# A change to a kernel

A Trainium2 kernel in Tile for eight cores. Each change is traced through the code before it is run; then its result is given, and at the end why.

## The inputs

From the reference program:

~~~python
D_MODEL = 1024
BATCH = 1
SEQ = 1024
DEPTH = 1
CHUNK = 64
HEAD_DIM = 64
POOL_WINDOWS = (2, 4, 8, 16)
POOL_WIDTH = D_MODEL // 4
POOL_GROUP = POOL_WIDTH // len(POOL_WINDOWS)
DSA_WIDTH = 3 * D_MODEL // 8
DSA_HEADS = DSA_WIDTH // HEAD_DIM
FOX_WIDTH = 3 * D_MODEL // 8
FOX_HEADS = FOX_WIDTH // HEAD_DIM
MIX_WIDTH = POOL_WIDTH + DSA_WIDTH + FOX_WIDTH
IDX_HEADS = 8
IDX_DIM = 32
DSA_TOPK_MAX = 256
DSA_QBLOCK = 32
FOX_QBLOCK = 128
RMS_EPS = 1e-6
IN_SIZES = (
    POOL_WIDTH, POOL_WIDTH,
    DSA_WIDTH, DSA_WIDTH, DSA_WIDTH, DSA_WIDTH,
    IDX_HEADS * IDX_DIM, IDX_DIM, IDX_HEADS,
    FOX_WIDTH, FOX_WIDTH, FOX_WIDTH, FOX_WIDTH,
    FOX_HEADS,
)
IN_COLS = 2 * POOL_WIDTH + 4 * DSA_WIDTH + IDX_HEADS * IDX_DIM + IDX_DIM + IDX_HEADS + 4 * FOX_WIDTH + FOX_HEADS
kernel_name = 'hybrid_pool_dsa_fox_chunk_causal'
_drawn_inputs = setup_float32
def setup_float32(seed: int = 0) -> dict:
    key = jax.random.key(0)
    ks = jax.random.split(key, 9)
    x = jax.random.normal(ks[0], (BATCH, SEQ, D_MODEL), jnp.float32)
    w_in = jax.random.normal(ks[1], (DEPTH, D_MODEL, IN_COLS), jnp.float32) * D_MODEL ** -0.5
    norm_g = 1.0 + 0.02 * jax.random.normal(ks[2], (DEPTH, D_MODEL), jnp.float32)
    pool_w = jax.random.normal(ks[3], (DEPTH, len(POOL_WINDOWS), POOL_GROUP, POOL_GROUP), jnp.float32) * POOL_GROUP ** -0.5
    pool_scale = 1.0 + 0.1 * jax.random.normal(ks[4], (DEPTH, POOL_WIDTH), jnp.float32)
    fox_bf = 3.0 + 0.5 * jax.random.normal(ks[5], (DEPTH, FOX_HEADS), jnp.float32)
    w_out = jax.random.normal(ks[6], (DEPTH, MIX_WIDTH, D_MODEL), jnp.float32) * MIX_WIDTH ** -0.5
    final_g = 1.0 + 0.02 * jax.random.normal(ks[7], (D_MODEL,), jnp.float32)
    return {'x': x, 'w_in': w_in, 'norm_g': norm_g, 'pool_w': pool_w, 'pool_scale': pool_scale,
            'fox_bf': fox_bf, 'w_out': w_out, 'final_g': final_g}
def setup_float32(seed=0):
    import zlib
    import numpy as np
    out = dict(_drawn_inputs(seed))
    spreads = {}
    factors = {'norm_g': 5.933, 'fox_bf': 4.402, 'final_g': 2.861}
    for name, (base, spread) in spreads.items():
        noise = np.random.default_rng([zlib.crc32(name.encode()), seed]).standard_normal(out[name].shape)
        drawn = base * np.exp(spread * noise) if base else spread * noise
        out[name] = __import__('jax').numpy.asarray(drawn.astype(out[name].dtype))
    for name, factor in factors.items():
        out[name] = (out[name] * factor).astype(out[name].dtype)
    return out
def setup_inputs():
    return {k: jnp.asarray(v).astype(jnp.bfloat16) for k, v in setup_float32(0).items()}
~~~

## The kernel

This version passes the check below.

~~~python
import contextlib
import numpy as np
from concourse import mybir
import concourse.bass as bass
from concourse.libnrt import PhysicalAddress, get_dma_mask_from_physical, logical_to_physical_core_id
F32 = mybir.dt.float32
F16 = mybir.dt.float16
BF = mybir.dt.bfloat16
ALU = mybir.AluOpType
ACT = mybir.ActivationFunctionType
GROUPS = [list(range(8))]
NITER = 9
NEG = -30000.0
def input_shard_spec():
    return {}
def _consts():
    p = np.arange(128)
    g, i = p // 16, p % 16
    lim = np.zeros((8, 128, 8), np.float32)
    pool = np.zeros((8, 128, 8, 128), np.float16)
    for c in range(8):
        pos = 128 * g + 16 * c + i
        n = (pos // 64 + 1) * 64
        n2 = 128 * (g + 1)
        lim[c, :, 0] = pos
        lim[c, :, 1] = n
        lim[c, :, 2] = 1024.0 / n2
        nn = np.maximum(n, 257).astype(np.float64)
        hi = np.sqrt(np.maximum(n2 - 256, 0) / 256.0) + 0.02
        lo = -np.sqrt(np.maximum(n2 / (nn - 255) - 1, 0)) - 0.02
        lo = np.where(n > 256, lo, -1.0)
        hi = np.where(n > 256, hi, 1.0)
        lim[c, :, 3] = 1 - 1024.0 / n2
        lim[c, :, 2] = 1024.0 / n2 * (hi - lo) ** 2
        lim[c, :, 4] = (n - 1) * 2.0 ** 97
        lim[c, :, 5] = -1024.0 / n2
        lim[c, :, 6] = -lo / (hi - lo)
        lim[c, :, 7] = np.where(n > 256, 3e38, -1e29)
        hpos = 128 * g + 16 * ((c + 7) % 8) + i
        for wi, wd in enumerate((2, 4, 8, 16)):
            cnt = np.minimum(pos + 1, wd).astype(np.float64)
            for s in range(2):
                src = pos if s == 0 else hpos
                d = pos[None, :] - src[:, None]
                m = ((d >= 0) & (d < wd) & (src[:, None] >= 0)) / cnt[None, :]
                if s == 1:
                    m = m * (src[:, None] // 16 == pos[None, :] // 16 - 1)
                else:
                    m = m * (src[:, None] // 16 == pos[None, :] // 16) - np.eye(128)
                pool[c, :, s * 4 + wi, :] = m
    cst = np.zeros((128, 408), np.float32)
    q2 = np.arange(128)
    cst[:, 0:128] = np.eye(128)
    cst[:, 128:256] = (q2[:, None] % 16 == (np.arange(128) // 8)[None, :])
    cst[:, 256:384] = (q2[:, None] <= q2[None, :])
    cst[:, 384:392] = (q2[:, None] // 16 == np.arange(8)[None, :])
    cst[:, 392:408] = (q2[:, None] // 8 == np.arange(16)[None, :])
    return lim, pool, cst
def kernel(tc, ins, outs):
    nc = tc.nc
    x, w_in, norm_g, pool_w = ins["x"], ins["w_in"], ins["norm_g"], ins["pool_w"]
    pool_scale, fox_bf, w_out, final_g = ins["pool_scale"], ins["fox_bf"], ins["w_out"], ins["final_g"]
    out = outs[0]
    lim_t, pool_t, cst_t = _consts()
    lim_d = nc.inline_tensor(lim_t, name="limtab")
    pool_d = nc.inline_tensor(pool_t, name="pooltab")
    one_d = nc.inline_tensor(np.ones((1, 6144), np.float16), name="onetab")
    cst_d = nc.inline_tensor(cst_t.astype(mybir.dt.np(BF)), name="csttab")
    pid = nc.sync.partition_id()
    wv = w_in[0].rearrange("(k p) c -> p k c", p=128)
    ENG = mybir.EngineType
    with contextlib.ExitStack() as es:
        sb = es.enter_context(tc.sbuf_pool(name="sb", bufs=1))
        wk = es.enter_context(tc.sbuf_pool(name="wk", bufs=2))
        ps = es.enter_context(tc.psum_pool(name="ps", bufs=2))
        es.enter_context(tc.manual_schedule())
        def T(shape, dt, name, tag=None):
            if tag:
                return sb.tile(shape, dt, name=name, tag=tag)
            return sb.tile(shape, dt, name=name)
        def big():
            return ps.tile([128, 1024], F32, name="big", tag="big", bufs=3)
        def small(shape=(128, 512), dt=F32):
            return ps.tile(list(shape), dt, name="small", tag="small", bufs=2)
        mm = nc.tensor.matmul
        dma = nc.sync.dma_start
        vec, act, pl = nc.vector, nc.scalar, nc.gpsimd
        def later(inst, after):
            tc.add_manual_dep(inst.ins, after.ins.name, mybir.DependencyInfo(mybir.DependencyClass.Sync, mybir.DependencyReason.DATA), reason="later")
        nb_ = [0]
        def bcast(dst, src, **kw):
            o = kw.pop("view", dst)
            sem = ag.sems[nb_[0]]
            nb_[0] += 1
            ag.remote_dma_broadcast_einops(o, src, remote_sem=sem, **kw)
            t = ag.last_trigger
            ag.wait_inc(sem, 16, acquire=[dst])
            return t
        ROWS = dict(repeat="R (g i) f -> S (R i) g f", sizes=dict(i=16))
        HV = [slice(0, 4), slice(4, 8)]
        H2 = [slice(0, 512), slice(512, 1024)]
        cst = T([128, 408], BF, "cst")
        act.dma_start(out=cst[:], in_=cst_d[:, :])
        g8 = T([8, 128], BF, "g8")
        act.dma_start(out=g8[:], in_=norm_g[0].rearrange("(k p) -> k p", k=8))
        act.preload_act_table_set("natural_log_exp_and_others")
        xo = T([128, 1024], BF, "xo")
        dma(out=xo[:], in_=x[0].rearrange("(g c i) d -> c g i d", g=8, c=8)[bass.ds(pid, 1), :, :, :].rearrange("o g i d -> (o g) i d"))
        lim = T([128, 8], F32, "lim")
        dma(out=lim[:], in_=lim_d[bass.ds(pid, 1), :, :].rearrange("o p t -> (o p) t"))
        widx = T([128, 8, 296], BF, "widx", tag="s_e")
        dma(out=widx[:], in_=wv[:, :, 2048:2344])
        wff = T([128, 8, 6], BF, "wff")
        dma(out=wff[:], in_=wv[:, :, 3880:3886])
        bfB = T([128, 6], BF, "bfB")
        dma(out=bfB[:], in_=fox_bf[0:1, :].broadcast_to([128, 6]))
        wk_ = [T([128, 8, 384], BF, "wk%d" % a, tag="t_wk%d" % a) for a in range(2)]
        wv_ = [None, T([128, 8, 384], BF, "wv1", tag="t_wv1")]
        wq_ = [T([128, 8, 384], BF, "wq%d" % a, tag="t_wq%d" % a) for a in range(2)]
        wg_ = [T([128, 8, 384], BF, "wg%d" % a) for a in range(2)]
        wp = T([128, 8, 512], BF, "wp")
        Qa = [T([67, 6, 128], F16, "QaF"), T([65, 6, 128], F16, "QaD")]
        Kg = [T([67, 128, 6, 8], F16, "KgF", tag="t_kg"), T([65, 128, 6, 8], F16, "KgD")]
        Vg = [T([128, 8, 390], F16, "VgF"), T([128, 8, 390], F16, "VgD")]
        ikg = T([96, 8, 128], F16, "ikg")
        lfg = T([128, 8, 6], F32, "lfg")
        pvg = T([128, 8, 256], F16, "pvg")
        agc = tc.collective(
            replica_groups=GROUPS, sems=7,
            shared_outs=[ikg[:], lfg[:], Kg[0][0:64], Vg[0][:], Kg[1][0:64], Vg[1][:], pvg[:]])
        ag = agc.__enter__()
        dma(out=wk_[0][:], in_=wv[:, :, 2728:3112])
        dma(out=wq_[0][:], in_=wv[:, :, 2344:2728])
        dma(out=Kg[0][64:65].rearrange("o m h g -> o (m h g)"), in_=one_d[:, :])
        def const(v, name):
            t = T([128, 1], F32, name)
            vec.memset(t[:], v)
            return t
        tiny, one1, mhalf = const(1e-20, "tiny"), const(1.0, "one1"), const(-0.5, "mhalf")
        th = const(0.5, "th")
        wrm = T([128, 512], F16, "wrm")
        vec.memset(wrm[:], 0.0)
        L = T([128, 1152], F16, "L")
        key = T([128, 1024], F32, "key", tag="s_c")
        pl.iota(key[:], pattern=[[1, 1024]], base=0, channel_multiplier=0, allow_small_or_imprecise_dtypes=True)
        key8 = T([128, 8], F32, "key8")
        pl.tensor_copy(key8[:], key[:, 0:8])
        on32 = T([128, 128], F32, "on32")
        pl.memset(on32[:], 1.0)
        on16 = T([128, 128], F16, "on16")
        pl.memset(on16[:], 1.0)
        kneg = T([128, 1024], F32, "kneg", tag="s_d")
        vec.tensor_scalar(out=kneg[:], in0=key[:], scalar1=-1e-6, scalar2=None, op0=ALU.mult)
        kbig = T([128, 1024], F32, "kbig", tag="t_wv0")
        vec.tensor_scalar(out=kbig[:], in0=key[:], scalar1=-(2.0 ** 97), scalar2=None, op0=ALU.mult)
        idb = cst[:, 0:128]
        idn = T([128, 128], F16, "idn")
        pl.tensor_copy(idn[:], idb)
        id32 = T([128, 128], F32, "id32")
        pl.tensor_copy(id32[:], idb)
        sel = T([128, 24], F32, "sel")
        pl.tensor_copy(sel[:], cst[:, 384:408])
        pl.memset(L[:].bitcast(F32), 0.0)
        vos = [T([128, 6, 65], F16, "vo%d" % a) for a in range(2)]
        for a in range(2):
            pl.memset(vos[a][:, :, 64:65], 1.0)
        psc_ = ps.tile([128, 1024], F32, name="score", tag="big", bufs=3)
        def warm(n):
            for _ in range(n):
                mm(psc_[:, 0:512], wrm[:, 0:128], wrm[:], start=True, stop=True)
        warm(7)
        junkA = T([128, 1024], BF, "junkA")
        def rstd(xt, name):
            ss = T([128, 1], F32, "ss" + name)
            act.activation(out=junkA[:], in_=xt, func=ACT.Square, scale=1.0 / 32, accum_out=ss[:])
            r = T([128, 1], F32, "r" + name)
            pl.tensor_scalar(out=ss[:], in0=ss[:], scalar1=1e-6, scalar2=None, op0=ALU.add)
            pl.tensor_tensor(out=r[:], in0=ss[:], in1=mhalf[:], op=ALU.pow)
            return r
        gT = T([128, 8], F32, "gT")
        pg = small([128, 8], BF)
        nc.tensor.transpose(pg[:], g8[:], cst[0:8, 0:8])
        vec.tensor_copy(gT[:], pg[:])
        pxs = [small([128, 4, 128], BF) for a in range(2)]
        for k in range(8):
            nc.tensor.transpose(pxs[k // 4][:, k % 4, :], xo[:, 128 * k:128 * k + 128], idb)
        warm(2)
        xg = T([128, 8, 128], F32, "xg", tag="s_f")
        hb = T([128, 8, 128], BF, "hb")
        lb = T([128, 8, 128], BF, "lb")
        for s in HV:
            vec.tensor_tensor(out=xg[:, s, :], in0=pxs[s.start // 4][:], in1=gT[:, s, None].broadcast_to([128, 4, 128]), op=ALU.mult)
        ro = rstd(xo[:], "o")
        dg = T([128, 128], F32, "dg")
        pl.tensor_scalar(out=dg[:], in0=id32[:], scalar1=ro[:], scalar2=None, op0=ALU.mult)
        for s in HV:
            act.copy(hb[:, s, :], xg[:, s, :])
            vec.tensor_tensor(out=lb[:, s, :], in0=xg[:, s, :], in1=hb[:, s, :], op=ALU.subtract)
        maskC = T([128, 1024], F16, "maskC")
        vec.tensor_scalar(out=maskC[:], in0=key[:], scalar1=lim[:, 0:1], scalar2=NEG, op0=ALU.is_gt, op1=ALU.mult)
        pl.memset(Qa[0][64:67], -1.0)
        pl.memset(Qa[0][64:65].bitcast(F32), 0.0)
        pi = big()
        for k in range(8):
            mm(pi[:, 0:296], hb[:, k, :], widx[:, k, :], start=(k == 0), stop=False)
        prb = small()
        mm(prb[:, 0:128], on32[:], dg[:], start=True, stop=True)
        for k in range(8):
            mm(pi[:, 0:296], lb[:, k, :], widx[:, k, :], start=False, stop=(k == 7))
        warm(3)
        rB = T([128, 128], F32, "rB")
        act.copy(rB[:], prb[:, 0:128])
        hT = T([128, 8, 128], F16, "hT")
        for s in HV:
            vec.tensor_tensor(out=hT[:, s, :], in0=xg[:, s, :], in1=rB[:, None, :].broadcast_to([128, 4, 128]), op=ALU.mult)
        zi = T([128, 296], F32, "zi")
        act.activation(out=zi[:, 256:296], in_=pi[:, 256:296], func=ACT.Copy, scale=ro[:])
        ziop = act.activation(out=zi[:, 0:256], in_=pi[:, 0:256], func=ACT.Copy, scale=ro[:])
        k3 = T([128, 96], F16, "k3")
        vec.tensor_copy(k3[:].rearrange("p (t d) -> p t d", d=32)[:, 0:3:2, :], zi[:, None, 256:288].broadcast_to([128, 2, 32]))
        vec.tensor_tensor(out=k3[:, 32:64], in0=zi[:, 256:288], in1=k3[:, 0:32], op=ALU.subtract)
        pk = small([96, 128], F16)
        nc.tensor.transpose(pk[:], k3[:], idn[:])
        k3T = T([96, 128], F16, "k3T")
        k3op = vec.tensor_copy(k3T[:], pk[:])
        bcast(ikg[:], k3T[:], repeat="R p f -> S p R f")
        pff = small()
        for k in range(8):
            mm(pff[:, 0:6], hT[:, k, :], wff[:, k, :], start=(k == 0), stop=(k == 7))
        iqv = zi[:, 0:256].rearrange("p (h d) -> p h d", h=8)
        q3 = T([128, 8, 96], F16, "q3")
        act.copy(q3[:, :, 32:64], iqv)
        u = T([128, 6], F32, "u")
        vec.tensor_tensor(out=u[:], in0=pff[:, 0:6], in1=bfB[:], op=ALU.add)
        vec.tensor_copy(q3[:, :, 0:32], iqv)
        vec.tensor_tensor(out=q3[:, :, 64:96], in0=iqv, in1=q3[:, :, 0:32], op=ALU.subtract)
        A = T([128, 16, 8], F32, "A")
        pl.tensor_tensor(
            out=A[:], in0=cst[:, 128:256].rearrange("p (q h) -> p q h", h=8),
            in1=zi[:, None, 288:296].broadcast_to([128, 16, 8]), op=ALU.mult)
        ua = T([128, 6], F32, "ua")
        act.activation(out=ua[:], in_=u[:], func=ACT.Abs)
        act.activation(out=ua[:], in_=ua[:], func=ACT.Exp, scale=-1.0)
        act.activation(out=ua[:], in_=ua[:], func=ACT.Ln, bias=one1[:])
        addm = T([128, 1024], F32, "addm")
        lf = T([128, 6], F32, "lf")
        lfop = vec.scalar_tensor_tensor(out=lf[:], in0=u[:], scalar=0.0, in1=ua[:], op0=ALU.min, op1=ALU.subtract)
        bcast(lfg[:], lf[:], **ROWS)
        vec.scalar_tensor_tensor(out=addm[:], in0=kbig[:], scalar=lim[:, 4:5], in1=kneg[:], op0=ALU.add, op1=ALU.min)
        wv_[0] = T([128, 8, 384], BF, "wv0", tag="t_wv0")
        def proj_T(w3, pt, ts=range(3)):
            for t in ts:
                for k in range(8):
                    mm(pt[:, 128 * t:128 * t + 128], w3[:, k, 128 * t:128 * t + 128], hT[:, k, :], start=(k == 0), stop=(k == 7))
        def k_evac(a, pt, cp):
            kT = T([64, 16, 6, 8], F16, "kT%d" % a)
            v = pt[:, 0:384].rearrange("p (t g i) -> p t g i", t=3, i=16)
            d = kT[:].rearrange("p i (t two) g -> p two t g i", two=2)
            cp(d[:, 0], v[0:64])
            op = cp(d[:, 1], v[64:128])
            return op, (Kg[a][0:64], kT[:].rearrange("p i h g -> p (i h g)"), dict(view=Kg[a][0:64].rearrange("p (r i) h g -> p r (i h g)", r=8), repeat="R p f -> S p R f"))
        def v_mm(a, pv):
            for k in range(8):
                mm(pv[:, 0:384], hT[:, k, :], wv_[a][:, k, :], start=(k == 0), stop=(k == 7))
        def v_evac(a, pv):
            op = act.copy(vos[a][:, :, 0:64], pv[:, 0:384].rearrange("p (h d) -> p h d", d=64))
            return op, (Vg[a][:], vos[a][:].rearrange("p h d -> p (h d)"), ROWS)
        def q_evac(a, pt, sc_):
            v = pt[:, 0:384].rearrange("p (t q) -> p t q", q=128)
            d = Qa[a][0:64].rearrange("p (t two) q -> p two t q", two=2)
            for j in range(2):
                act.activation(out=d[:, j], in_=v[64 * j:64 * j + 64], func=ACT.Copy, scale=sc_)
        pkq = psc_[:, 512:1024]
        proj_T(wk_[0], pkq, ts=[0, 1])
        pq = small([96, 8, 128], F16)
        for h in range(8):
            nc.tensor.transpose(pq[:, h, :], q3[:, h, :], idn[:])
        plw = small()
        mm(plw[:, 0:8], A[:].rearrange("p q h -> p (q h)"), sel[:, 0:8], start=True, stop=True)
        proj_T(wk_[0], pkq, ts=[2])
        iqT = T([96, 128, 8], F16, "iqT", tag="t_iqT")
        act.copy(iqT[:, 64:128, :].rearrange("p q h -> p h q"), pq[:, :, 64:128])
        act.copy(iqT[:, 0:64, :].rearrange("p q h -> p h q"), pq[:, :, 0:64])
        iwc = T([128, 8], F32, "iwc")
        vec.tensor_copy(iwc[:], plw[:, 0:8])
        vec.tensor_tensor(
            out=L[:].rearrange("p (g c) -> p g c", c=144)[:, :, 0:16],
            in0=sel[:, None, 8:24].broadcast_to([128, 8, 16]), in1=iwc[:, :, None].broadcast_to([128, 8, 16]), op=ALU.mult)
        k0op, (d_, s_, kw_) = k_evac(0, pkq, vec.tensor_copy)
        bcast(d_, s_, **kw_)
        later(dma(out=wv_[0][:], in_=wv[:, :, 3112:3496]), k0op)
        dma(out=wk_[1][:, 0:4], in_=wv[:, 0:4, 896:1280])
        PTs = [T([128, 8, 128], F16, "PT%d" % j) for j in range(3)]
        for t in PTs:
            pl.memset(t[:, 4:8, 0:64], 0.0)
        l16 = T([128, 2, 48], F16, "l16")
        lgv = lfg[:].rearrange("p g h -> p (g h)")
        pl.tensor_copy(l16[:, 0], lgv)
        pl.tensor_tensor(out=l16[:, 1], in0=lgv, in1=l16[:, 0], op=ALU.subtract)
        Rs = {}
        pds = {}
        def dots(g):
            n = 128 * (g + 1)
            pd = big() if g >= 4 else small()
            for h0 in range(0, n, 512):
                m = min(512, n - h0)
                rhs = ikg[:].rearrange("p r (g i) -> p g r i", i=16)[:, h0 // 128:(h0 + m) // 128]
                mm(pd[:, h0:h0 + m], iqT[:, 16 * g:16 * g + 16, :].rearrange("p q h -> p (q h)"), rhs, start=True, stop=True)
            pds[g] = pd
        def relu(g):
            n = 128 * (g + 1)
            if g >= 4:
                R = wk.tile([128, 1024], F16, name="R", tag="R", bufs=4)
            else:
                R = wk.tile([128, 512], F16, name="Rl", tag="Rl", bufs=3)
            if g % 2 == 1 or g == 0:
                act.activation(out=R[:, 0:n], in_=pds[g][:, 0:n], func=ACT.Relu)
            else:
                vec.tensor_scalar(out=R[:, 0:n], in0=pds[g][:, 0:n], scalar1=0.0, scalar2=None, op0=ALU.max)
            Rs[g] = R
        def score(g):
            n = 128 * (g + 1)
            for h0 in range(0, n, 512):
                m = min(512, n - h0)
                mm(psc_[:, h0:h0 + m], L[:, 128 * g:128 * g + 128], Rs[g][:, h0:h0 + m], start=(g == 7), stop=(g == (0 if h0 == 0 else 4)))
        def dr(*gs):
            for g in gs:
                dots(g)
            for g in gs:
                relu(g)
        dr(7, 6, 3, 2)
        dots(5)
        relu(5)
        score(7)
        dots(4)
        relu(4)
        dr(1, 0)
        score(6)
        score(3)
        score(5)
        score(2)
        score(1)
        score(4)
        score(0)
        pf = small()
        for j in range(2):
            mm(pf[:, 0:48], cst[:, 256:384], l16[:, j, :], start=(j == 0), stop=False)
        for j in range(2):
            for g in range(7):
                mm(pf[:, 6 * g + 6:48], on16[:], l16[:, j, None, 6 * g:6 * g + 6].broadcast_to([128, 7 - g, 6]), start=False, stop=(j == 1 and g == 6))
        Fc = T([128, 48], F32, "Fc")
        F16t = T([128, 2, 48], F16, "F16t")
        act.copy(Fc[:].rearrange("p (h g) -> p h g", h=6), pf[:, 0:48].rearrange("p (g h) -> p h g", h=6))
        pl.tensor_copy(F16t[:, 0, :], Fc[:])
        pl.tensor_tensor(out=F16t[:, 1, :], in0=Fc[:], in1=F16t[:, 0, :], op=ALU.subtract)
        for a in range(2):
            dma(out=Kg[0][65 + a:66 + a].rearrange("o m h g -> o m (h g)"), in_=F16t[:, a, :])
        dma(out=wk_[1][:, 4:8], in_=wv[:, 4:8, 896:1280])
        act.preload_act_table_set("exp_and_others")
        pq0 = small()
        proj_T(wq_[0], pq0)
        bst = T([128, 2, 6], F32, "bst")
        mv = T([128, 2], F32, "mv")
        sc = T([128, 1024], F32, "sc", tag="s_d")
        u16 = T([128, 1024], F16, "u16")
        m2, va, rs, nb = (T([128, 1], F32, n) for n in ("m2", "va", "rs", "nb"))
        vec.bn_stats(out=bst[:, 1, :], in_=psc_[:, 512:1024])
        vec.bn_stats(out=bst[:, 0, :], in_=psc_[:, 0:512])
        vec.bn_aggr(out=mv[:], in_=bst[:])
        vec.scalar_tensor_tensor(out=m2[:], in0=mv[:, 0:1], scalar=lim[:, 3:4], in1=mv[:, 0:1], op0=ALU.mult, op1=ALU.mult)
        vec.scalar_tensor_tensor(out=va[:], in0=m2[:], scalar=mv[:, 1:2], in1=tiny[:], op0=ALU.add, op1=ALU.max)
        vec.tensor_scalar(out=va[:], in0=va[:], scalar1=lim[:, 2:3], scalar2=None, op0=ALU.mult)
        vec.tensor_scalar(out=nb[:], in0=mv[:, 0:1], scalar1=lim[:, 5:6], scalar2=None, op0=ALU.mult)
        pl.tensor_tensor(out=rs[:], in0=va[:], in1=mhalf[:], op=ALU.pow)
        pl.tensor_scalar(out=nb[:], in0=rs[:], scalar1=nb[:], scalar2=lim[:, 6:7], op0=ALU.mult, op1=ALU.add)
        for c in (H2[1], H2[0]):
            vec.tensor_tensor(out=sc[:, c], in0=psc_[:, c], in1=addm[:, c], op=ALU.add)
        dma(out=wv_[1][:], in_=wv[:, :, 1280:1664])
        dma(out=wq_[1][:], in_=wv[:, :, 512:896])
        q_evac(0, pq0, 0.125)
        ptab = T([128, 8, 128], F16, "ptab")
        pw = T([64, 4, 64], BF, "pw")
        psc = T([64, 256], BF, "psc")
        gF = T([128, 1024], BF, "gF")
        mixed = T([128, 1024], F16, "mixed")
        G = T([128, 1024], F16, "G")
        mx = T([128, 12], F32, "mx")
        nm16 = T([128, 12], F16, "nm16")
        junkS = T([128, 1024], BF, "junkS")
        junk16 = T([128, 1024], F16, "junk16")
        def max_S(a, h, mask=None):
            pS = big()
            kk = 67 if a == 0 else 64
            for hf in range(2):
                rhs = Kg[a][0:kk, :, h, 4 * hf:4 * hf + 4].rearrange("p m g -> p g m")
                mm(pS[:, 512 * hf:512 * hf + 512], Qa[a][0:kk, h, :], rhs, start=True, stop=mask is None)
                if mask is not None:
                    mm(pS[:, 512 * hf:512 * hf + 512], idn[:], mask[:, 512 * hf:512 * hf + 512], start=False, stop=True)
            return pS
        S16s = {}
        def fox_S(h):
            on_pool = h == 3
            pS = max_S(0, h, None if on_pool else maskC)
            S16s[h] = wk.tile([128, 1024], F16, name="S16", tag="R", bufs=4)
            act.copy(S16s[h][:], pS[:])
            if on_pool:
                pl.tensor_tensor(out=S16s[h][:], in0=S16s[h][:], in1=maskC[:], op=ALU.add)
        def fox_max(h):
            vec.tensor_scalar(out=junk16[:], in0=S16s[h][:], scalar1=1.0, scalar2=-60000.0, op0=ALU.mult, op1=ALU.max, accum_out=mx[:, h:h + 1])
        Sm = {}
        Ps = {}
        def dsa_max(h, pS):
            Sm[h] = T([128, 1024], F32, "Sm%d" % h, tag=("s_f", "s_c", "s_e")[h % 3])
            vec.tensor_tensor_reduce(out=Sm[h][:], in0=pS[:], in1=maskD[:], op0=ALU.add, op1=ALU.min, scale=1.0, scalar=1e30, accum_out=mx[:, 6 + h:7 + h])
        def dsa_E(h, parts=1):
            Ps[h] = wk.tile([128, 1024], F16, name="P", tag="R", bufs=4)
            for c in ([slice(0, 1024)] if parts == 1 else H2):
                act.activation(out=Ps[h][:, c], in_=Sm[h][:, c], func=ACT.Exp, scale=-1.0, bias=mx[:, 6 + h:7 + h])
        def dsa_T(h, pT, k0, k1):
            for kb in range(k0, k1):
                q0 = 0 if kb < 4 else 64
                nc.tensor.transpose(pT[:, kb, q0:128], Ps[h][q0:128, 128 * kb:128 * kb + 128], idn[q0:128, q0:128])
        def dsa_ev(pt, pT, k0, cp):
            q0 = 0 if k0 < 4 else 64
            cp(pt[:, k0:k0 + 4, q0:128], pT[:, k0:k0 + 4, q0:128])
        def negmax(a, h0, n, pm):
            j0 = 6 * a + h0
            for j in range(n):
                mm(pm[64:65, 128 * j:128 * j + 128], nm16[:, j0 + j:j0 + j + 1], idn[:], start=True, stop=True)
            act.copy(Qa[a][64:65, h0:h0 + n, :], pm[64:65, 0:128 * n].rearrange("p (h q) -> p h q", q=128))
        def att_S(a, h, mask, pS):
            kk = 67 if a == 0 else 65
            for kb in range(8):
                q0 = 0 if kb < 4 else 64
                o = kb * 128 if kb < 4 else 512 + (kb - 4) * 64
                w = 128 - q0
                mm(pS[:, o:o + w], Kg[a][0:kk, :, h, kb], Qa[a][0:kk, h, q0:128], start=True, stop=False)
                m1 = min(128, 16 * (kb + 1)) if a == 0 else 128
                mm(pS[:, o:o + m1 - q0], mask[:, 128 * kb:128 * kb + 128], idn[:, q0:m1], start=False, stop=True)
        cnt = [0]
        def att_E(pS):
            pt = PTs[cnt[0] % 3]
            cnt[0] += 1
            act.activation(out=pt[:, 0:4, :], in_=pS[:, 0:512].rearrange("p (k q) -> p k q", q=128), func=ACT.Exp)
            act.activation(out=pt[:, 4:8, 64:128], in_=pS[:, 512:768].rearrange("p (k q) -> p k q", q=64), func=ACT.Exp)
            return pt
        def att_V(a, h, pt, po):
            for kb in range(8):
                mm(po[:, 65 * h:65 * h + 65], pt[:, kb, :], Vg[a][:, kb, 65 * h:65 * h + 65], start=(kb == 0), stop=(kb == 7))
        def att_fin(po, c0):
            rv = T([128, 6], F32, "rv%d" % c0)
            pv = po[:, 0:390].rearrange("p (h e) -> p h e", e=65)
            vec.reciprocal(rv[:, :, None], pv[:, :, 64:65])
            o = T([128, 6, 64], F16, "o%d" % c0)
            vec.tensor_tensor(out=o[:], in0=pv[:, :, 0:64], in1=rv[:, :, None].broadcast_to([128, 6, 64]), op=ALU.mult)
            return o
        def gate(o, c0, eng):
            eng.tensor_tensor(out=mixed[:, c0:c0 + 384], in0=o[:].rearrange("p h d -> p (h d)"), in1=G[:, c0:c0 + 384], op=ALU.mult)
        def silu(pz, c0, n):
            gt = T([128, n], F32, "gt%d" % c0)
            gh = T([128, n], F16, "gh%d" % c0)
            act.activation(out=gh[:, 0:n], in_=pz, func=ACT.Copy, scale=0.5)
            act.activation(out=gt[:, 0:n], in_=pz, func=ACT.Tanh, scale=0.5)
            pl.tensor_tensor(out=gt[:, 0:n], in0=gt[:, 0:n], in1=gh[:, 0:n], op=ALU.mult)
            pl.tensor_tensor(out=G[:, c0:c0 + n], in0=gt[:, 0:n], in1=gh[:, 0:n], op=ALU.add)
        def gates(pgz, parts):
            for (o0, n0, wt) in parts:
                for k in range(8):
                    mm(pgz[:, o0:o0 + n0], hT[:, k, :], wt(k), start=(k == 0), stop=(k == 7))
        GA = ((384, 128, lambda k: wg_[1][:, k, 0:128]), (512, 256, lambda k: wg_[1][:, k, 128:384]))
        GB = ((0, 384, lambda k: wg_[0][:, k, :]),)
        def pool_1(pz, o0, c0):
            for k in range(8):
                mm(pz[:, o0:o0 + 256], hT[:, k, :], wp[:, k, c0:c0 + 256], start=(k == 0), stop=(k == 7))
        pvs = T([128, 256], F16, "pvs")
        pvh = T([128, 256], F16, "pvh")
        pws = T([64, 256], F16, "pws")
        def send_pool():
            bcast(pvg[:], pvs[:], repeat="R p f -> S p R f")
            hbk = (pid + 7) % 8
            dma(out=pvh[:], in_=pvg[:, bass.ds(hbk, 1), :].rearrange("p o f -> p (o f)"))
        wo5 = T([128, 3, 1024], BF, "wo5", tag="t_wk0")
        wo0 = T([128, 2, 1024], BF, "wo0", tag="t_wq0")
        wov = w_out[0].rearrange("(k p) c -> p k c", p=128)
        cn = T([128, 1], F32, "cn")
        ta = T([128, 1], F32, "ta")
        pts = {}
        poF = None
        def fox_neg(h0):
            vec.tensor_scalar(out=nm16[:, h0:h0 + 3], in0=mx[:, h0:h0 + 3], scalar1=-1.0, scalar2=None, op0=ALU.mult)
            negmax(0, h0, 3, small())
        def fox_att(h):
            pS = big()
            att_S(0, h, maskC, pS)
            pts[h] = att_E(pS)
        for c in (H2[1], H2[0]):
            act.activation(out=u16[:, c], in_=sc[:, c], func=ACT.Relu, scale=rs[:], bias=nb[:])
        pv0 = small()
        v_mm(0, pv0)
        v0op, (d_, s_, kw_) = v_evac(0, pv0)
        bcast(d_, s_, **kw_)
        fox_S(0)
        fox_S(1)
        pk1 = small()
        proj_T(wk_[1], pk1)
        k1op, (d_, s_, kw_) = k_evac(1, pk1, act.copy)
        bcast(d_, s_, **kw_)
        fox_S(2)
        pv1 = small()
        v_mm(1, pv1)
        v1op, (d_, s_, kw_) = v_evac(1, pv1)
        bcast(d_, s_, **kw_)
        later(dma(out=wp[:], in_=wv[:, :, 0:512]), v1op)
        dma(out=wg_[1][:], in_=wv[:, :, 3496:3880])
        dma(out=ptab[:], in_=pool_d[bass.ds(pid, 1), :, :, :].rearrange("o p s t -> (o p) s t"))
        dma(out=pw[:], in_=pool_w[0].rearrange("g c d -> c g d"))
        dma(out=psc[:], in_=pool_scale[0:1, :].broadcast_to([64, 256]))
        w = 0.5
        for it in range(NITER):
            w *= 0.5
            vec.tensor_scalar(out=junk16[:], in0=u16[:], scalar1=th[:], scalar2=0.0, op0=ALU.is_ge, op1=ALU.add, accum_out=cn[:])
            vec.tensor_scalar(out=ta[:], in0=cn[:], scalar1=256.0, scalar2=2 * w, op0=ALU.is_ge, op1=ALU.mult)
            step, op = (w, ALU.subtract) if it < NITER - 1 else (2.0 ** -11, ALU.add)
            vec.scalar_tensor_tensor(out=th[:], in0=ta[:], scalar=step, in1=th[:], op0=op, op1=ALU.add)
            for h in {0: (0,), 1: (1,), 3: (2,), 5: (4, 3, 5)}.get(it, ()):
                fox_max(h)
            if it == 3:
                fox_S(3)
                fox_S(4)
                fox_neg(0)
                fox_S(5)
                fox_att(0)
                fox_att(1)
                pq1 = big()
                proj_T(wq_[1], pq1)
                poF = small()
            if it == 5:
                fox_neg(3)
                fox_att(2)
                att_V(0, 0, pts[0], poF)
                att_V(0, 1, pts[1], poF)
                q_evac(1, pq1, -0.125)
                fox_att(3)
                ppv = small()
                pool_1(ppv, 0, 0)
                pvop = act.copy(pvs[:], ppv[:, 0:256])
                later(dma(out=wg_[0][:], in_=wv[:, :, 1664:2048]), pvop)
                dma(out=wo5[:], in_=wov[:, 5:8])
                send_pool()
                wo2 = T([128, 3, 1024], BF, "wo2", tag="t_wv0")
                wo = [wo0[:, 0], wo0[:, 1], wo2[:, 0], wo2[:, 1], wo2[:, 2], wo5[:, 0], wo5[:, 1], wo5[:, 2]]
                dma(out=wo0[:], in_=wov[:, 0:2])
                dma(out=wo2[:], in_=wov[:, 2:5])
                dma(out=gF[:], in_=final_g[:].rearrange("(o d) -> o d", o=1).broadcast_to([128, 1024]))
                pl.tensor_tensor(out=pws[:], in0=pw[:].rearrange("p g d -> p (g d)"), in1=psc[:], op=ALU.mult)
                att_V(0, 2, pts[2], poF)
                fox_att(4)
                pgz = big()
                gates(pgz, GA)
                att_V(0, 3, pts[3], poF)
                fox_att(5)
                silu(pgz[:, 384:768], 640, 384)
                ya = T([128, 7, 1024], BF, "ya", tag="t_kg")
                att_V(0, 4, pts[4], poF)
                pM = {0: max_S(1, 0)}
                att_V(0, 5, pts[5], poF)
                pM[1] = max_S(1, 1)
        c16 = T([128, 1024], F16, "c16")
        vec.tensor_scalar(out=c16[:], in0=u16[:], scalar1=th[:], scalar2=0.0, op0=ALU.is_ge, op1=ALU.add, accum_out=cn[:])
        w2 = T([128, 1024], F32, "w2", tag="s_c")
        vec.scalar_tensor_tensor(out=w2[:], in0=c16[:], scalar=-1e30, in1=sc[:], op0=ALU.mult, op1=ALU.add)
        oh = T([128, 8], F32, "oh")
        rj = T([128, 1], F32, "rj")
        vec.tensor_scalar(out=rj[:], in0=cn[:], scalar1=-1.0, scalar2=255.0, op0=ALU.mult, op1=ALU.add)
        vec.tensor_scalar(out=rj[:], in0=rj[:], scalar1=7.0, scalar2=0.0, op0=ALU.min, op1=ALU.max)
        m8 = T([128, 8], F32, "m8")
        vec.max(out=m8[:], in_=w2[:])
        vec.tensor_scalar(out=oh[:], in0=key8[:], scalar1=rj[:], scalar2=None, op0=ALU.is_equal)
        tau = T([128, 1], F32, "tau")
        oj = T([128, 8], F32, "oj")
        vec.tensor_tensor_reduce(out=oj[:], in0=oh[:], in1=m8[:], op0=ALU.mult, op1=ALU.add, scale=1.0, scalar=0.0, accum_out=tau[:])
        vec.tensor_scalar(out=tau[:], in0=tau[:], scalar1=-1e29, scalar2=lim[:, 7:8], op0=ALU.max, op1=ALU.min)
        maskD = T([128, 1024], F16, "maskD")
        vec.tensor_scalar(out=maskD[:], in0=sc[:], scalar1=tau[:], scalar2=-NEG, op0=ALU.is_lt, op1=ALU.mult)
        mT = T([128, 8, 128], F16, "mT", tag="t_iqT")
        def mix_T(k0, k1, pt=None, cp=None):
            if pt is None:
                pt = ps.tile([128, 8, 128], F16, name="pmt", tag="big", bufs=3)
            for k in range(k0, k1):
                nc.tensor.transpose(pt[:, k, :], mixed[:, 128 * k:128 * k + 128], idn[:])
            (cp or act.copy)(mT[:, k0:k1, :], pt[:, k0:k1, :])
        def out_mm(py2, k0, k1, hfs=(0, 1)):
            for hf in hfs:
                for k in range(k0, k1):
                    mm(py2[hf][:, 0:512], mT[:, k, :], wo[k][:, 512 * hf:512 * hf + 512], start=False, stop=(k == 4))
        poD = small()
        oD = T([128, 6, 64], F16, "oD")
        rvD = T([128, 6], F32, "rvD")
        def dsa_fin(h0, h1):
            pv = poD[:, 65 * h0:65 * h1].rearrange("p (h e) -> p h e", e=65)
            vec.reciprocal(rvD[:, h0:h1, None], pv[:, :, 64:65])
            vec.tensor_tensor(out=oD[:, h0:h1], in0=pv[:, :, 0:64], in1=rvD[:, h0:h1, None].broadcast_to([128, h1 - h0, 64]), op=ALU.mult)
            vec.tensor_tensor(out=mixed[:, 256 + 64 * h0:256 + 64 * h1], in0=oD[:, h0:h1].rearrange("p h d -> p (h d)"), in1=G[:, 256 + 64 * h0:256 + 64 * h1], op=ALU.mult)
        dsa_max(0, pM[0])
        dsa_max(1, pM[1])
        dsa_E(0)
        oF = att_fin(poF, 640)
        gate(oF, 640, pl)
        pl.memset(ya[:].rearrange("p r d -> p (r d)").bitcast(F32), 0.0)
        poD = small()
        pM[2] = max_S(1, 2)
        pz = big()
        gates(pz, GB)
        for h in range(5):
            pt = PTs[h % 3]
            if h + 2 < 6:
                dsa_max(h + 2, pM[h + 2])
            dsa_E(h + 1, 2 if h == 4 else 1)
            pT = small([128, 8, 128], F16)
            dsa_T(h, pT, 0, 8)
            for k0 in (0, 4):
                dsa_ev(pt, pT, k0, vec.tensor_copy if h in (1, 2, 3, 4) else act.copy)
            if h + 3 < 6:
                pM[h + 3] = max_S(1, h + 3)
            if h >= 1:
                att_V(1, h - 1, PTs[(h - 1) % 3], poD)
            if h == 0:
                pool_1(pz, 512, 256)
            if h == 2:
                silu(pz[:, 512:768], 0, 256)
                silu(pz[:, 0:384], 256, 384)
                ppT = big()
                for w in range(4):
                    mm(ppT[0:64, 128 * w:128 * w + 128], pvs[:, 64 * w:64 * w + 64], ptab[:, w, :], start=True, stop=False)
                    mm(ppT[0:64, 128 * w:128 * w + 128], pvh[:, 64 * w:64 * w + 64], ptab[:, 4 + w, :], start=False, stop=True)
                pTm = T([64, 512], F16, "pT")
            if h == 3:
                act.copy(pTm[:], ppT[0:64, 0:512])
                mix_T(5, 8, None, vec.tensor_copy)
                for w in range(4):
                    mm(ppT[:, 512 + 64 * w:576 + 64 * w], pTm[:, 128 * w:128 * w + 128], pws[:, 64 * w:64 * w + 64], start=True, stop=True)
                py2 = [big(), big()]
                mm(py2[0][:, 0:512], idn[:], xo[:, 0:512], start=True, stop=False)
            if h == 4:
                mm(py2[1][:, 0:512], idn[:], xo[:, 512:1024], start=True, stop=False)
                vec.tensor_tensor(out=mixed[:, 0:256], in0=ppT[:, 512:768], in1=G[:, 0:256], op=ALU.mult)
                dsa_fin(0, 4)
                out_mm(py2, 5, 8, (0,))
        pTs = [small([128, 8, 128], F16), ps.tile([128, 8, 128], F16, name="pT5", tag="big", bufs=3)]
        for a in range(2):
            dsa_T(5, pTs[a], 4 * a, 4 * a + 4)
        for a in range(2):
            dsa_ev(PTs[5 % 3], pTs[a], 4 * a, act.copy)
        att_V(1, 4, PTs[4 % 3], poD)
        mix_T(0, 4, small([128, 8, 128], F16))
        out_mm(py2, 5, 8, (1,))
        att_V(1, 5, PTs[5 % 3], poD)
        dsa_fin(4, 6)
        act.preload_act_table_set("natural_log_exp_and_others")
        out_mm(py2, 0, 4, (0,))
        mix_T(4, 5, small([128, 8, 128], F16))
        out_mm(py2, 0, 2, (1,))
        out_mm(py2, 4, 5, (0,))
        out_mm(py2, 2, 4, (1,))
        out_mm(py2, 4, 5, (1,))
        ss2 = T([128, 2], F32, "ss2")
        ry = T([128, 1], F32, "ry")
        y = T([128, 1024], F32, "y", tag="s_e")
        yo = T([128, 1024], BF, "yo")
        for a in range(2):
            c = H2[a]
            act.activation(out=junkA[:, c], in_=py2[a][:, 0:512], func=ACT.Square, scale=1.0 / 32, accum_out=ss2[:, a:a + 1])
            if a == 0:
                vec.tensor_scalar(out=ss2[:, 0:1], in0=ss2[:, 0:1], scalar1=1e-6, scalar2=None, op0=ALU.add)
            vec.tensor_tensor(out=y[:, c], in0=py2[a][:, 0:512], in1=gF[:, c], op=ALU.mult)
        act.activation(out=ry[:], in_=ss2[:, 1:2], func=ACT.Ln, bias=ss2[:, 0:1])
        act.activation(out=ry[:], in_=ry[:], func=ACT.Exp, scale=-0.5)
        vec.tensor_scalar(out=yo[:, 448:1024], in0=y[:, 448:1024], scalar1=ry[:], scalar2=None, op0=ALU.mult)
        act.activation(out=yo[:, 0:448], in_=y[:, 0:448], func=ACT.Copy, scale=ry[:])
        agc.__exit__(None, None, None)
        PC = [slice(0, 272), slice(272, 560), slice(560, 1024)]
        with tc.collective(replica_groups=GROUPS, shared_outs=[ya[:]], sems=3) as cc:
            for arm in tc.SwitchCoreId([ENG.Pool]):
                rank = arm.logical % 8
                chip = [logical_to_physical_core_id(arm.logical - rank + r, arm.node_id_4) for r in range(8)]
                masks = [get_dma_mask_from_physical(c, chip[0]) for c in chip]
                pa = PhysicalAddress.from_phys(chip[0], node_id=arm.node_id_4)
                for a in range(3) if rank else ():
                    cc.remote_dma(ya[:, rank - 1, PC[a]], yo[:, PC[a]], remote_sem=cc.sems[a], pid=pa.pnc, routing_id=pa.rid, dma_engine_mask=masks[rank])
                if rank == 0:
                    cc.wait_entry_barrier(synchronizes=[ya[:]])
                    for a in range(3):
                        cc.wait_inc(cc.sems[a], sum(bin(m).count("1") for m in masks[1:]), acquire=[ya[:, :, PC[a]]])
        ov = out[0].rearrange("(g c i) d -> c g i d", g=8, c=8)
        dma(out=ov[0], in_=yo[:])
        for a in range(3):
            for c in range(1, 8):
                eng = (nc.sync, pl, act, pl)[(7 * a + c - 1) % 4]
                eng.dma_start(out=ov[c][:, :, PC[a]], in_=ya[:, c - 1, PC[a]])
~~~

## The check

Each version is built for the chip and then run in the instruction-level simulator with its race detector on. The run must end, and the outputs must be finite and agree with the reference within bounds. A version can fail by a data race, a semaphore race, a deadlock, NaN or inf, wrong values, a read of memory that it has not written, or a refusal by the build. The simulator fills memory that was never written with NaN and refuses most reads of bytes that still belong to an earlier tile. Tile gives a tile its slot at its first write; tiles of one tag take their slots in the order in which the code first writes them, while other ready work may be reordered; a deadlock over slots is found when the kernel is built. The race detector takes semaphore waits and drains, with what follows from them, as order. Queue order serves between TensorE's matmuls and transposes, except in the row-tile case below; on another engine it does not order a compute instruction's write after an earlier compute instruction's read, whatever the distance. It also counts as data races, when nothing orders them, two engines on one PSUM bank and 32-partition quadrant, reads included; two matmuls from different row tiles of one tiling mode into one bank and quadrant; and two Pool instructions in which different Q7 cores both read or both write the same 16 partitions, the cores being counted from each operand's start partition. A wait on an engine's compute instruction covers its earlier compute instructions. Most reads of SBUF or PSUM bytes last written under another tensor's name are refused, padding included.

## Change 1, to the kernel above

~~~diff
--- before.py
+++ after.py
@@ -379,8 +379,8 @@
         dma(out=wq_[1][:], in_=wv[:, :, 512:896])
         q_evac(0, pq0, 0.125)
         ptab = T([128, 8, 128], F16, "ptab")
-        pw = T([64, 4, 64], BF, "pw")
-        psc = T([64, 256], BF, "psc")
+        pw = T([128, 2, 64], BF, "pw")
+        psc = T([128, 256], BF, "psc")
         gF = T([128, 1024], BF, "gF")
         mixed = T([128, 1024], F16, "mixed")
         G = T([128, 1024], F16, "G")
@@ -474,7 +474,8 @@
                 mm(pz[:, o0:o0 + 256], hT[:, k, :], wp[:, k, c0:c0 + 256], start=(k == 0), stop=(k == 7))
         pvs = T([128, 256], F16, "pvs")
         pvh = T([128, 256], F16, "pvh")
-        pws = T([64, 256], F16, "pws")
+        pws = T([128, 2, 64], F16, "pws")
+        pvT = T([128, 2, 128], F16, "pvT")
         def send_pool():
             bcast(pvg[:], pvs[:], repeat="R p f -> S p R f")
             hbk = (pid + 7) % 8
@@ -513,8 +514,8 @@
         later(dma(out=wp[:], in_=wv[:, :, 0:512]), v1op)
         dma(out=wg_[1][:], in_=wv[:, :, 3496:3880])
         dma(out=ptab[:], in_=pool_d[bass.ds(pid, 1), :, :, :].rearrange("o p s t -> (o p) s t"))
-        dma(out=pw[:], in_=pool_w[0].rearrange("g c d -> c g d"))
-        dma(out=psc[:], in_=pool_scale[0:1, :].broadcast_to([64, 256]))
+        dma(out=pw[:], in_=pool_w[0].rearrange("(a b) c d -> (b c) a d", b=2))
+        dma(out=psc[:], in_=pool_scale[0:1, :].broadcast_to([128, 256]))
         w = 0.5
         for it in range(NITER):
             w *= 0.5
@@ -542,19 +543,28 @@
                 q_evac(1, pq1, -0.125)
                 fox_att(3)
                 ppv = small()
-                pool_1(ppv, 0, 0)
-                pvop = act.copy(pvs[:], ppv[:, 0:256])
+                for a in range(2):
+                    for k in range(8):
+                        mm(ppv[:, 128 * a:128 * a + 128], wp[:, k, 128 * a:128 * a + 128], hT[:, k, :], start=(k == 0), stop=(k == 7))
+                pvop = act.copy(pvT[:], ppv[:, 0:256].rearrange("p (a t) -> p a t", a=2))
+                for b in range(2):
+                    r = slice(64 * b, 64 * b + 64)
+                    pl.tensor_tensor(out=pws[r], in0=pw[r], in1=psc[r].rearrange("p (a b d) -> p a b d", a=2, b=2)[:, :, b], op=ALU.mult)
                 later(dma(out=wg_[0][:], in_=wv[:, :, 1664:2048]), pvop)
                 dma(out=wo5[:], in_=wov[:, 5:8])
-                send_pool()
                 wo2 = T([128, 3, 1024], BF, "wo2", tag="t_wv0")
                 wo = [wo0[:, 0], wo0[:, 1], wo2[:, 0], wo2[:, 1], wo2[:, 2], wo5[:, 0], wo5[:, 1], wo5[:, 2]]
                 dma(out=wo0[:], in_=wov[:, 0:2])
                 dma(out=wo2[:], in_=wov[:, 2:5])
                 dma(out=gF[:], in_=final_g[:].rearrange("(o d) -> o d", o=1).broadcast_to([128, 1024]))
-                pl.tensor_tensor(out=pws[:], in0=pw[:].rearrange("p g d -> p (g d)"), in1=psc[:], op=ALU.mult)
                 att_V(0, 2, pts[2], poF)
                 fox_att(4)
+                ppw = small()
+                for g in range(4):
+                    r = slice(64 * (g % 2), 64 * (g % 2) + 64)
+                    mm(ppw[:, 64 * g:64 * g + 64], pvT[r, g // 2, :], pws[r, g // 2, :], start=True, stop=True)
+                act.copy(pvs[:], ppw[:, 0:256])
+                send_pool()
                 pgz = big()
                 gates(pgz, GA)
                 att_V(0, 3, pts[3], poF)
@@ -631,19 +641,15 @@
                 silu(pz[:, 0:384], 256, 384)
                 ppT = big()
                 for w in range(4):
-                    mm(ppT[0:64, 128 * w:128 * w + 128], pvs[:, 64 * w:64 * w + 64], ptab[:, w, :], start=True, stop=False)
-                    mm(ppT[0:64, 128 * w:128 * w + 128], pvh[:, 64 * w:64 * w + 64], ptab[:, 4 + w, :], start=False, stop=True)
-                pTm = T([64, 512], F16, "pT")
+                    mm(ppT[:, 64 * w:64 * w + 64], ptab[:, w, :], pvs[:, 64 * w:64 * w + 64], start=True, stop=False)
+                    mm(ppT[:, 64 * w:64 * w + 64], ptab[:, 4 + w, :], pvh[:, 64 * w:64 * w + 64], start=False, stop=True)
             if h == 3:
-                act.copy(pTm[:], ppT[0:64, 0:512])
                 mix_T(5, 8, None, vec.tensor_copy)
-                for w in range(4):
-                    mm(ppT[:, 512 + 64 * w:576 + 64 * w], pTm[:, 128 * w:128 * w + 128], pws[:, 64 * w:64 * w + 64], start=True, stop=True)
                 py2 = [big(), big()]
                 mm(py2[0][:, 0:512], idn[:], xo[:, 0:512], start=True, stop=False)
             if h == 4:
                 mm(py2[1][:, 0:512], idn[:], xo[:, 512:1024], start=True, stop=False)
-                vec.tensor_tensor(out=mixed[:, 0:256], in0=ppT[:, 512:768], in1=G[:, 0:256], op=ALU.mult)
+                vec.tensor_tensor(out=mixed[:, 0:256], in0=ppT[:, 0:256], in1=G[:, 0:256], op=ALU.mult)
                 dsa_fin(0, 4)
                 out_mm(py2, 5, 8, (0,))
         pTs = [small([128, 8, 128], F16), ps.tile([128, 8, 128], F16, name="pT5", tag="big", bufs=3)]
~~~

### Trace

1. The hunks in order.
 - `pw` goes from [64,4,64] to [128,2,64], and `psc` from [64,256] to [128,256].
 - `pws` becomes F16 [128,2,64], and a new `pvT` F16 [128,2,128] appears.
 - The DMAs of `pw` and `psc` take the new shapes.
 - At `it == 5`, `ppv` now holds the transposed projection. `pvT` is copied from it, and two Pool multiplies fill the halves of `pws`. A new `ppw = small()` takes four matmuls, `pvs` is copied from it, and `send_pool()` moves below `fox_att(4)`.
 - At h = 2, `ppT` takes `ptab` as stationary and `pvs`/`pvh` as moving. `pTm` and the four `pws` matmuls of h = 3 go.
 - At h = 4, `ppT[:, 0:256]` is read.

2. Do the new weight loads put the right values in place? `"(a b) c d -> (b c) a d"` with b=2 puts group 2a+b, input channel c, on partition 64b+c at slot a. In the source, b steps 4096 elements and c steps 64 with count 64, so (b c) merges to one stride of 64. `psc[r].rearrange("p (a b d) ...")[:, :, b]` gives column 128a+64b+d, which is scale channel 64(2a+b)+d. Both inputs and the output of the multiply are [64,2,64]. The halves b=0 and b=1 together write all 128 partitions of `pws` before it is read. The values are right.

3. The Pool pair: are its cores in conflict? The first multiply uses partitions 0-63 and the second 64-127, each counted from its own start. Their reads of `pw` and `psc` and their writes of `pws` are on disjoint partitions. No other Pool instruction touches those three names; the two multiplies themselves do not conflict.

4. `ppv`: for a = 0 and 1, `mm(ppv[:, 128 * a:128 * a + 128], wp[:, k, 128 * a:...], hT[:, k, :], ...)` has K = 128 and M = 128. Its group for a=0 is finished at k=7 before the group for a=1 starts, so clearing the bank's bits at a=1 does not harm finished sums. `pvT[p, a, t]` then holds channel 128a+p of token t. The copy reads fp32 PSUM and writes F16 SBUF on ScalarE, which is legal.

5. `ppw`, by hand. `r = slice(64 * (g % 2), 64 * (g % 2) + 64)`.
 - g=0: stationary `pvT[0:64, 0, :]`, moving `pws[0:64, 0, :]`, output columns 0-63.
 - g=1: `pvT[64:128, 0, :]`, `pws[64:128, 0, :]`, output columns 64-127.
 - g=2: rows 0-63, slot 1, columns 128-191.
 - g=3: rows 64-127, slot 1, columns 192-255.
 The arithmetic is right: group g has its channels at 128(g//2)+64(g%2), and each matmul has `start=True, stop=True` over its own columns.

6. Does anything order g=0's write against g=1's? K is 64 in each, so the row tile is given by the operands' start partition: row 0 for even g, row 64 for odd g. It is one tiling mode, 64 rows by 128 columns. `small()` is [128,512] F32, 2048 bytes per partition, which is exactly one bank; all four outputs cover partitions 0-127, so all four quadrants of that bank are shared.
 Queue order between TensorE instructions does not serve across row tiles of one tiling mode in one bank and quadrant. The Trainium skill's PSUM page says different row tiles may not access one bank at the same time and that software has to synchronise them; it records the collision error, or silently wrong sums for narrow outputs.
 Could Tile's own tracking insert a wait? For two TensorE instructions on one bank it relies on queue order alone, and two row tiles in one bank are its stated exception.
 Could another wait stand in? g=1 may wait for the second Pool multiply, but that multiply does not wait for g=0, and g=0 and g=1 have no engine between them. For g=2 after g=1 there is not even that. The pairs 0-1, 1-2 and 2-3 are all unordered. This is a fault.

7. Is there a like pair in the passing code that would show otherwise? `dsa_T` uses `Ps[h][q0:128, ...]` with q0 = 0 for kb < 4 (128 rows) and q0 = 64 for kb ≥ 4. Those are two tiling modes, and within the 64-row mode only row 64 occurs. `max_S` for DSA uses K=64 from row 0 only. `negmax` uses all 128 rows. So no printed place before the change has row 0 and row 64 of the 64-row mode in one PSUM tile.

8. Slots for `ppw`: tag "small" has two. `poF` holds one from `att_V(0, 0, ...)` until `att_fin`. `ppv` holds the other until the copy to `pvT`, which is issued before `fox_att(4)`. Slots come from the free pool, as shown by `poD` being held while each h takes a fresh `pT`, so `ppw` gets `ppv`'s slot. No cycle forms.

9. `send_pool` moved: it is still the seventh `bcast`, so it takes `ag.sems[6]`. `pvs` is written whole by `act.copy(pvs[:], ppw[:, 0:256])` before it. `pvh` is still loaded before h = 2 reads it. `wg_[0]` still waits on `pvop`, whose input matmuls come after `wv1`'s use. Nothing is lost.

10. `ppT` at h = 2: for each w, `ptab[:, w, :]` (K=128, M=128) times `pvs` columns 64w to 64w+63, then the `ptab[:, 4 + w, :]` part with `start=False`. The group of w ends before w+1 clears the bits. The mixing over tokens commutes with the channel matrix, so the results match apart from rounding. F16 keeps `pvs` well within range. At h = 4 the DVE reads `ppT[:, 0:256]`, with only `G` from SBUF. It is read before the tile is released, as before.

11. Space: `pw` and `pws` lose 256 bytes each, `pvT` adds 512, and `pTm` loses 1024. The total shrinks.

12. Weighing: values, slots, shapes and semaphores hold. The one fault is in step 6, and it is certain on any schedule, because the four matmuls alternate between row tiles in one bank with nothing between them. The forecast is that the race detector reports two matmuls of different row tiles on `ppw`'s bank.

Verdict before the run: it fails with a data race (chance of passing: 4 in 100).

### Result

The version failed with a data race.

~~~text
concourse.bass_interp.WorkerRaceCondition: Worker process crashed during simulation: 1 (exit code 1), 3 (exit code 1), 5 (exit code 1), 7 (exit code 1), 8 (exit code 1)
Worker 1 raised bass_rust.PsumBankConflict: PSUM bank conflict (core 0): PE WRITE(small_799) and the earlier PE WRITE(small_799) both use PSUM bank 6, partitions 0-31, and nothing orders them: the earlier instruction is PE instruction #712 and engine PE is only synchronized with PE instructions through #662. PSUM collision: two Tensor Engine matmuls from different row tiles (stationary operands at SBUF partitions 0 and 64, tiling mode 64x128) write the same PSUM bank quadrant (partitions 0-127 and 0-127) without ordering. The PE array runs different row tiles of one tiling mode concurrently; o [cut]
Prior Instruction I-800 :  PE Matmult wait:S[Pool_88]>=27 out=[dt.float32@small_799_set:[[512, 128], [1, 64]]] in=[dt.float16@pws_482_set:[[128, 64], [1, 64]], dt.float16@pvT_483_set:[[256, 64], [1, 128]]] start_tensor_calc=True stop_tensor_calc=True tile_size=(64, 128) tile_position=(0, 0) ldweights=False  layer=timed_kernel
Current Instruction I-801 :  PE Matmult wait:S[Pool_88]>=28 out=[dt.float32@small_799_set+64:[[512, 128], [1, 64]]] in=[dt.float16@pws_482_set+8192:[[128, 64], [1, 64]], dt.float16@pvT_483_set+16384:[[256, 64], [1, 128]]] start_tensor_calc=True stop_tensor_calc=True tile_size=(64, 128) tile_position=(64, 0) ldweights=False  layer=timed_kernel
Prior Instruction Traceback:
File "kernel.py", line 565, in kernel
mm(ppw[:, 64 * g:64 * g + 64], pvT[r, g // 2, :], pws[r, g // 2, :], start=True, stop=True)
Current Instruction Traceback:
File "kernel.py", li
~~~

## Trying a fix

Step 6 found this. `small_799` is `ppw`; I-800 (g=0, tile_position (0, 0)) and I-801 (g=1, tile_position (64, 0)) meet in PSUM bank 6, with PE synchronized only through #662, before #712. Full-height matmuls over a block-diagonal `pws` remove the row tiles.

~~~diff
--- before.py
+++ after.py
@@ -475,5 +475,5 @@
         pvs = T([128, 256], F16, "pvs")
         pvh = T([128, 256], F16, "pvh")
-        pws = T([128, 2, 64], F16, "pws")
+        pws = T([128, 2, 128], F16, "pws")
         pvT = T([128, 2, 128], F16, "pvT")
         def send_pool():
@@ -550,5 +550,6 @@
                 for b in range(2):
                     r = slice(64 * b, 64 * b + 64)
-                    pl.tensor_tensor(out=pws[r], in0=pw[r], in1=psc[r].rearrange("p (a b d) -> p a b d", a=2, b=2)[:, :, b], op=ALU.mult)
+                    pl.memset(pws[r, :, 64 * (1 - b):64 * (1 - b) + 64], 0.0)
+                    pl.tensor_tensor(out=pws[r, :, 64 * b:64 * b + 64], in0=pw[r], in1=psc[r].rearrange("p (a b d) -> p a b d", a=2, b=2)[:, :, b], op=ALU.mult)
                 later(dma(out=wg_[0][:], in_=wv[:, :, 1664:2048]), pvop)
                 dma(out=wo5[:], in_=wov[:, 5:8])
@@ -561,7 +562,6 @@
                 fox_att(4)
                 ppw = small()
-                for g in range(4):
-                    r = slice(64 * (g % 2), 64 * (g % 2) + 64)
-                    mm(ppw[:, 64 * g:64 * g + 64], pvT[r, g // 2, :], pws[r, g // 2, :], start=True, stop=True)
+                for a in range(2):
+                    mm(ppw[:, 128 * a:128 * a + 128], pvT[:, a, :], pws[:, a, :], start=True, stop=True)
                 act.copy(pvs[:], ppw[:, 0:256])
                 send_pool()
~~~

Both matmuls now use 128 rows, so queue order serves. Each output column sums its own 64 channels plus products with zero. The memset and multiply of one half share a start partition, hence the same Q7 cores, and together fill `pws`. It grows by 256 bytes per partition, still below the kernel before the change. The main risk is a second fault later on, in the moved `send_pool` or in `ppT`, that the first one hid; steps 9 and 10 speak against it. Chance of passing: 90 in 100.

The patched version passed the check.

The run confirms the build and the simulated check of the patched version, which was not run on a chip. The patch cures the fault. It keeps the transposed `ppv`, the moved `send_pool()` and the new `ppT` order, and gives up the 64-row contraction: half of the rows behind each `ppw` column now carry zero weights. Two Pool memsets are added.

## Why change 1 failed

The rule that decides the case comes from the check and the message: queue order does not serve between TensorE matmuls from different row tiles of one tiling mode into one PSUM bank and quadrant. Before the change nothing needed such an order here. The projection and mixing matmuls used all 128 rows, and the four with `pws` contracted 64 rows that all started at partition 0, so they shared one row tile.

A chip would be harmed too: the Trainium skill's PSUM page reports `PSUM_COLLISION` (error 1004) for different row tiles of one mode in one bank × quadrant at 4 or more fp32 columns per matmul; these write 64. This kernel on a chip: not run.

The trace in hindsight. The forecast before the run was right, and step 6 decided it. Its remark that g=1 may wait for the second Pool multiply, without that wait ordering it after g=0, agrees with the two Pool waits printed in the message.

Step 8 rested on how slots come free, which the pass of the patched version settles for the build. That version keeps the transposed `ppv`, the moved `send_pool()` and the new `ppT` order, so its pass bears out steps 4, 9 and 10 in the simulator.

To carry over. When matmuls contract over operands that start at different partitions, such as 0 and 64, check that the outputs of different row tiles of one tiling mode do not share a PSUM bank and quadrant without a wait or an explicit drain between them; disjoint columns and queue order do not protect them.
